# A change to a kernel

A Trainium2 kernel in Tile. Each change is traced through the code before it is run; then its result is given, and at the end why.

## The inputs

From the reference program:

~~~python
D_MODEL = 1024
BATCH = 1
SEQ = 256
DEPTH = 4
GRID_W = 64
CTX_LEN = 256
N_MIXERS = 3
D_FF = 4 * D_MODEL
EPS = 1e-6
GLA_HEADS = 4
GLA_KEY_DIM = D_MODEL // 2
GLA_VAL_DIM = D_MODEL
GLA_DK = GLA_KEY_DIM // GLA_HEADS
GLA_DV = GLA_VAL_DIM // GLA_HEADS
GLA_RANK = 16
GLA_TAU = 16.0
GLA_CHUNK = 64
CONV_WIDTH = 31
CONV_PAD = CONV_WIDTH // 2
ATTN_HEAD_DIM = 64
ATTN_Q_HEADS = D_MODEL // ATTN_HEAD_DIM
ATTN_KV_HEADS = 4
ATTN_GROUP = ATTN_Q_HEADS // ATTN_KV_HEADS
ATTN_Q_DIM = ATTN_Q_HEADS * ATTN_HEAD_DIM
ATTN_KV_DIM = ATTN_KV_HEADS * ATTN_HEAD_DIM
ATTN_BLOCK = 128
ATTN_SCALE = ATTN_HEAD_DIM ** -0.5
ROPE_THETA = 10000.0
N_GLA = (DEPTH + 2) // 3
N_CONV = (DEPTH + 1) // 3
N_ATTN = DEPTH // 3
kernel_name = "hybrid_gla_conformer_gqa_dit_trunk"
_drawn_inputs = setup_inputs
def setup_inputs(seed: int = 0) -> dict:
    key = jax.random.key(seed)
    ks = iter(jax.random.split(key, 40))
    D = D_MODEL
    def nrm(shape, scale):
        return jax.random.normal(next(ks), shape, jnp.float32) * scale
    return {
        "x": nrm((BATCH, SEQ, D), 1.0),
        "c": nrm((BATCH, D), 1.0),
        "ctx": nrm((BATCH, CTX_LEN, D), 1.0),
        "c_ctx": nrm((D,), 1.0),
        "w_mod": nrm((DEPTH, D, 6 * D), 0.5 * D ** -0.5),
        "b_mod": nrm((DEPTH, 6 * D), 0.01),
        "g_norm_mix": 1.0 + nrm((DEPTH, D), 0.02),
        "g_norm_mlp": 1.0 + nrm((DEPTH, D), 0.02),
        "w_mlp_in": nrm((DEPTH, D, D_FF), D ** -0.5),
        "w_mlp_out": nrm((DEPTH, D_FF, D), D_FF ** -0.5),
        "gla_w_in": nrm((N_GLA, D, 2 * GLA_KEY_DIM + 2 * GLA_VAL_DIM), D ** -0.5),
        "gla_w_g1": nrm((N_GLA, 2, D, GLA_RANK), D ** -0.5),
        "gla_w_g2": nrm((N_GLA, 2, GLA_RANK, GLA_KEY_DIM), GLA_RANK ** -0.5),
        "gla_b_g": nrm((N_GLA, 2, GLA_KEY_DIM), 0.1),
        "gla_g_head": 1.0 + nrm((N_GLA, GLA_DV), 0.02),
        "gla_w_out": nrm((N_GLA, GLA_VAL_DIM, D), GLA_VAL_DIM ** -0.5),
        "conv_w_pw1": nrm((N_CONV, D, 2 * D), D ** -0.5),
        "conv_b_pw1": nrm((N_CONV, 2 * D), 0.01),
        "conv_w_dw": nrm((N_CONV, CONV_WIDTH, D), CONV_WIDTH ** -0.5),
        "conv_b_dw": nrm((N_CONV, D), 0.01),
        "conv_ln_g": 1.0 + nrm((N_CONV, D), 0.02),
        "conv_ln_b": nrm((N_CONV, D), 0.01),
        "conv_w_pw2": nrm((N_CONV, D, D), D ** -0.5),
        "conv_b_pw2": nrm((N_CONV, D), 0.01),
        "attn_w_qkv": nrm((N_ATTN, D, ATTN_Q_DIM + 2 * ATTN_KV_DIM), D ** -0.5),
        "attn_g_q": 1.0 + nrm((N_ATTN, ATTN_HEAD_DIM), 0.02),
        "attn_g_k": 1.0 + nrm((N_ATTN, ATTN_HEAD_DIM), 0.02),
        "attn_w_out": nrm((N_ATTN, ATTN_Q_DIM, D), ATTN_Q_DIM ** -0.5),
    }
def setup_inputs(seed=0):
    import zlib
    import numpy as np
    out = dict(_drawn_inputs(seed))
    spreads = {}
    factors = {'g_norm_mix': 5.015,
     'g_norm_mlp': 3.285,
     'gla_b_g': 4.385,
     'gla_g_head': 8.0,
     'conv_b_pw1': 48.187,
     'conv_b_dw': 40.055,
     'conv_ln_g': 52.841,
     'conv_ln_b': 200.0,
     'conv_b_pw2': 64.0,
     'attn_g_q': 27.93,
     'attn_g_k': 31.069}
    for name, (base, spread) in spreads.items():
        noise = np.random.default_rng([zlib.crc32(name.encode()), seed]).standard_normal(out[name].shape)
        drawn = base * np.exp(spread * noise) if base else spread * noise
        out[name] = __import__('jax').numpy.asarray(drawn.astype(out[name].dtype))
    for name, factor in factors.items():
        out[name] = (out[name] * factor).astype(out[name].dtype)
    return out
~~~

## The kernel

This version passes the check below. Parts that the changes do not touch are left out, as marked.

~~~python
from contextlib import ExitStack
import concourse.bass as bass
import concourse.tile as tile
from concourse import mybir
from concourse._compat import with_exitstack
F32 = mybir.dt.float32
FR = mybir.dt.float32r
U8 = mybir.dt.uint8
ACTF = mybir.ActivationFunctionType
ALU = mybir.AluOpType
AX = mybir.AxisListType
P = 128
D = 1024
KD = 8
T = 512
N_CTX = 256
EPS = 1e-6
CH = 64
TAPS = 31
PAD = 15
HEAD_SCALE = 128.0 ** -0.5
ATT_SCALE = 0.125
TAU = 16.0
EXP_LN = "natural_log_exp_and_others"
C_GMIX, C_GMLP, C_BMOD = 0, 32, 64
C_BG = C_BMOD + 192
C_GH = C_BG + 16
C_BPW1 = C_GH + 4
C_BDW = C_BPW1 + 16
C_LNG = C_BDW + 8
C_LNB = C_LNG + 8
# ... lines 32 to 38 stand in the diff
    nc = tc.nc
    cst = ctx.enter_context(tc.tile_pool(name="cst", bufs=1))
    wp = ctx.enter_context(tc.tile_pool(name="wp", bufs=1))
    ap_ = ctx.enter_context(tc.tile_pool(name="acts", bufs=1))
    sm = ctx.enter_context(tc.tile_pool(name="small", bufs=1))
    pp = ctx.enter_context(tc.tile_pool(name="pp", bufs=1, space=bass.MemoryType.PSUM))
    act = nc.scalar.activation
    stt = nc.vector.scalar_tensor_tensor
# ... lines 47 to 58 stand in the diff
    par = cst.tile([P, N_PAR], F32, name="par")
    ident = cst.tile([P, P], F32, name="ident")
# ... lines 61 to 73 stand in the diff
    nc.sync.dma_start(out=cs, in_=io["cs"])
    nc.sync.dma_start(out=par, in_=io["par"])
    nc.sync.dma_start(out=ident, in_=io["ident"])
    def load_x():
        for k in range(KD):
            nc.sync.dma_start(out=x[:, k], in_=io["xt"][k])
# ... lines 80 to 113 stand in the diff
        hi = alloc(name="hi", dt=FR)
        act(out=hi[:, cols], in_=src, func=ACTF.Copy)
        lo = alloc(name="lo", dt=FR)
        tt(out=lo[:, cols], in0=src, in1=hi.bitcast(F32)[:, cols], op=ALU.subtract)
        return hi, lo
    def htile(name="h", dt=F32):
        return ap_.tile([P, T], dt, tag="h", name=name, bufs=16)
    def mm3(o, w, wsl, a, cols, first, last):
        wh, wl = w
        ah, al = a
        mm(out=o, lhsT=wh[:, wsl], rhs=ah[:, cols], start=first, stop=False)
        mm(out=o, lhsT=wh[:, wsl], rhs=al[:, cols], start=False, stop=False)
        mm(out=o, lhsT=wl[:, wsl], rhs=ah[:, cols], start=False, stop=last)
    def project(srcs, acts, cols, done, first=3):
        n = 0
        while n < len(srcs):
            many = first if n == 0 else 1
# ... lines 131 to 144 stand in the diff
                tok = slice(t * P, t * P + P)
                for i in range(2):
                    k = 2 * kk + i
                    ah, al = acts[k]
                    ws = slice(i * T, i * T + T)
# ... lines 150 to 167 stand in the diff
        for j in range(4):
            o = 16 * b + 4 * j
# ... lines 170 to 186 stand in the diff
        r = sm.tile([P, 64], F32, tag="rs_r", name="rs_r", bufs=3)[:, 0:n]
        act(out=r, in_=v, func=ACTF.Ln)
        act(out=r, in_=r, func=ACTF.Exp, scale=-0.5)
        a = sm.tile([P, 64], F32, tag="rs_a", name="rs_a", bufs=2)[:, 0:n]
        tt(out=a, in0=r, in1=r, op=ALU.mult)
# ... lines 192 to 205 stand in the diff
                   start=q == 0, stop=q == len(srcs) - 1)
        return ps
    def norm(gain, shift, streams=(0, 1)):
        lo_c, hi_c = streams[0] * N_CTX, streams[-1] * N_CTX + N_CTX
        cols = slice(lo_c, hi_c)
        acc = st("acc")
        for k in range(KD):
            if k == 0:
                act(out=acc[:, cols], in_=x[:, k, cols], func=ACTF.Square)
            else:
                sq = tmp("sq")
                act(out=sq[:, cols], in_=x[:, k, cols], func=ACTF.Square)
                tt(out=acc[:, cols], in0=acc[:, cols], in1=sq[:, cols], op=ALU.add)
        blocks = range(lo_c // P, hi_c // P)
        s = sums([acc], blocks)
        rs = spread(rsqrt(s[:, 0:len(blocks)], len(blocks), 1.0 / D), blocks)
        h = []
        for k in range(KD):
            u = tmp("u")
            hi, lo = htile("hhi", FR), htile("hlo", FR)
# ... lines 226 to 240 left out
    def mlp(i, streams=(0, 1)):
        cols = slice(streams[0] * N_CTX, streams[-1] * N_CTX + N_CTX)
# ... lines 243 to 254 left out
        def g_out(g):
            project([io["w_mlp_out"][i, 8 * g + m] for m in range(8)], [s_of[g, k] for k in range(8)],
                    cols, lambda m, p: residual(m, p, gate, streams), first=1)
        g_in(0)
        for g in range(1, 4):
            g_in(g)
            g_out(g - 1)
        g_out(3)
    def gla(i, j, last):
        h = norm(amix[i], modt[i][:, 0:8])
        qs = slice(N_CTX, T) if last else slice(0, T)
        q0 = qs.start
        oblk = (2, 3) if last else (0, 1, 2, 3)
# ... lines 268 to 281 stand in the diff
        z1 = hd("z1s")
        act(out=z1, in_=zp, func=ACTF.Copy)
        v = {}
        def v_group(cg):
            def done(ps):
                for t in range(4):
                    v[t, cg] = st("v")
# ... lines 289 to 299 stand in the diff
                m = tmp("gm")
                ts(out=m, in0=ps, scalar1=bg, scalar2=0.0, op0=ALU.add, op1=ALU.min)
                act(out=a, in_=a, func=ACTF.Exp, scale=-1.0)
                act(out=a, in_=a, func=ACTF.Ln, bias=1.0)
                tt(out=m, in0=m, in1=a, op=ALU.subtract)
                b = st("lg")
                rev = slice(None) if d == 0 else slice(None, None, -1)
                nc.vector.tensor_tensor_scan(out=b[:, rev], data0=mask, data1=m[:, rev], initial=0.0,
                                             op0=ALU.mult, op1=ALU.add)
                lg[d, hh] = b
        qk = {}
        def qk_head(hh):
            def dq(m, p):
                qk["q", hh] = p
            def dk(m, p):
                qk["k", hh] = p
            project([io["gla_q"][j, hh]], h, qs, dq, first=1)
            project([io["gla_k"][j, hh]], h, full, dk, first=1)
        rt = {}
        def r_tiles(ms):
            def done(n, p):
                rt[ms[n]] = st("r")
                act(out=rt[ms[n]][:, qs], in_=p[:, qs], func=ACTF.Silu)
# ... lines 323 to 329 stand in the diff
                b = lg[d, hh]
                e = hd("e")
                act(out=e, in_=b, func=ACTF.Exp, scale=1.0 / TAU)
                act(out=b, in_=b, func=ACTF.Exp, scale=-1.0 / TAU)
                ev = e.rearrange("p (c t) -> p c t", t=CH)
                el = ev[:, :, CH - 1:CH] if d == 0 else ev[:, :, 0:1]
                eb = sm.tile([P, 8, 1], F32, tag="eb", name="eb", bufs=4)
                nc.vector.tensor_copy(out=eb, in_=el)
                dec = sm.tile([P, 4], F32, tag="dec", name="dec", bufs=4)
                tt(out=dec, in0=eb[:, 0::2, 0], in1=eb[:, 1::2, 0], op=ALU.mult)
                qb = hd("qb")
                stt(out=qb[:, qs], in0=qp_[:, qs], scalar=HEAD_SCALE, in1=e[:, qs], op0=ALU.mult, op1=ALU.mult)
# ... lines 342 to 344 left out
                tt(out=kd.rearrange("p (c t) -> p c t", t=CH), in0=kb.rearrange("p (c t) -> p c t", t=CH),
                   in1=eb.to_broadcast([P, 8, CH]), op=ALU.mult)
                c1, c2 = (0, 1) if d == 0 else (1, 0)
                def half(tl, c, lo=0):
                    return tl.rearrange("p (b c t) -> p b c t", c=2, t=CH)[:, lo:, c]
                qx = e
                o0 = q0 // P
                ebv = eb.rearrange("p (b c) o -> p b c o", c=2)
                act(out=half(qx, c1, o0), in_=half(qb, c1, o0), func=ACTF.Copy)
                tt(out=half(qx, c2, o0), in0=half(qb, c2, o0),
                   in1=ebv[:, o0:, c1].to_broadcast([P, 4 - o0, CH]), op=ALU.mult)
                kx = b
# ... lines 357 to 363 stand in the diff
                act(out=kt[:, 0:3 * P], in_=pt[:, 0:3 * P], func=ACTF.Copy)
# ... lines 365 to 374 stand in the diff
                        stt(out=s, in0=prev, scalar=dec[:, bl:bl + 1], in1=ps[:, 0:256],
                            op0=ALU.mult, op1=ALU.add)
# ... lines 377 to 385 stand in the diff
                for w, o0 in ((lo_, 0), (hi_, CH)):
                    mm(out=a_ps[o0:o0 + CH, o0:o0 + CH], lhsT=kf[:, w], rhs=qf[:, w], start=True, stop=True)
                    mm(out=a_ps[o0:o0 + CH, P:P + CH], lhsT=kr[:, w], rhs=qr[:, w], start=True, stop=True)
                mm(out=a_ps[0:CH, CH:P], lhsT=kdf[:, lo_], rhs=qf[:, hi_], start=True, stop=True)
                mm(out=a_ps[CH:P, 0:CH], lhsT=kdr[:, hi_], rhs=qr[:, lo_], start=True, stop=True)
                a = ap_.tile([P, P], F32, tag="a", name="a", bufs=2)
                tt(out=a, in0=a_ps[:, 0:P], in1=twice, op=ALU.mult)
                for o0 in (0, CH):
                    w = slice(o0, o0 + CH)
                    nc.vector.copy_predicated(out=a[w, w], mask=upper[w], data=a_ps[w, P:P + CH])
                for eh in range(2):
                    o = op[eh][:, t0:t0 + P]
                    sl = slice(P * eh, P * eh + P)
                    hs = sf.get(bl), sr.get(bl)
                    seq = [(v[bl, hh // 2][:, 256 * (hh % 2) + P * eh:256 * (hh % 2) + P * eh + P], a)]
                    if hs[0] is not None:
                        seq.append((hs[0][:, sl], qxf[:, t0:t0 + P]))
                    if hs[1] is not None:
# ... lines 404 to 416 stand in the diff
                y = tmp("y")
# ... lines 418 to 436 stand in the diff
        h = norm(amix[i], modt[i][:, 0:8])
        full = slice(0, T)
        cv = {}
        def glu(c):
            got = {}
            def done(n, p):
                if n == 0:
                    got["a"] = p
                else:
                    sg = tmp("sg")
                    act(out=sg, in_=p, func=ACTF.Sigmoid, bias=par[:, C_BPW1 + 8 + c:C_BPW1 + 9 + c])
                    u = st("u")
                    stt(out=u, in0=got["a"], scalar=par[:, C_BPW1 + c:C_BPW1 + c + 1], in1=sg,
                        op0=ALU.add, op1=ALU.mult)
                    got["u"] = u
            project([io["conv_pw1"][c], io["conv_pw1"][8 + c]], h, full, done, first=2)
            return got["u"]
        taps = [PAD] + [w for w in range(TAPS) if w != PAD]
        def spans(w):
            s = w - PAD
# ... lines 457 to 498 stand in the diff
            act(out=sq, in_=cv[c], func=ACTF.Square)
            us[c] = sq
            for b in range(4):
                mm(out=sps[:, b:b + 1], lhsT=cv[c][:, b * P:b * P + P], rhs=ones,
                   start=n == 0 and b == 0, stop=n == 7 and b == 3)
            if n == 0:
                sq_acc = st("sq_acc")
                nc.vector.tensor_copy(out=sq_acc, in_=sq)
            else:
                tt(out=sq_acc, in0=sq_acc, in1=sq, op=ALU.add)
        s2 = sums([sq_acc], range(4))
        mean = sm.tile([P, 4], F32, tag="ln_m", name="ln_m")
        ts(out=mean, in0=sps[:, 0:4], scalar1=1.0 / D, scalar2=None, op0=ALU.mult)
        var = sm.tile([P, 4], F32, tag="ln_v", name="ln_v")
        tt(out=var, in0=mean, in1=mean, op=ALU.mult)
        stt(out=var, in0=s2[:, 0:4], scalar=1.0 / D, in1=var, op0=ALU.mult, op1=ALU.subtract)
# ... lines 515 to 521 stand in the diff
            tt(out=cv[c], in0=cv[c], in1=ms, op=ALU.subtract)
            act(out=cv[c], in_=cv[c], func=ACTF.Silu, scale=par[:, C_LNG + c:C_LNG + c + 1],
                bias=par[:, C_LNB + c:C_LNB + c + 1])
            y.append(split(cv[c], htile))
        nc.scalar.preload_act_table_set(EXP_LN)
        def done(m, p):
            t = tmp("pw2")
            act(out=t, in_=p, func=ACTF.Identity, bias=par[:, C_BPW2 + m:C_BPW2 + m + 1])
            residual(m, t, modt[i][:, 16:24], (0, 1))
# ... lines 531 to 536 stand in the diff
        def heads(ps, a, n, t, r):
            q = tmp("qh")[:, 0:n * 64]
            q3 = q.rearrange("p (h e) -> p h e", e=64)
            tt(out=q3, in0=ps.rearrange("p (h e) -> p h e", e=64), in1=r.unsqueeze(2).to_broadcast([P, n, 64]),
               op=ALU.mult)
            if t < 2:
                tt(out=q3, in0=q3, in1=gqk[:, a].unsqueeze(1).to_broadcast([P, n, 64]), op=ALU.mult)
                return q
            w = tmp("qw")[:, 0:n * 64]
            w3 = w.rearrange("p (h e) -> p h e", e=64)
            for hf in range(2):
                o, s = slice(32 * hf, 32 * hf + 32), slice(32 - 32 * hf, 64 - 32 * hf)
                tt(out=w3[:, :, o], in0=q3[:, :, s],
                   in1=ropeg[:, 1, a, t - 2, o].unsqueeze(1).to_broadcast([P, n, 32]), op=ALU.mult)
            tt(out=q3, in0=q3, in1=ropeg[:, 0, a, t - 2].unsqueeze(1).to_broadcast([P, n, 64]), op=ALU.mult)
            tt(out=q, in0=q, in1=w, op=ALU.add)
            return q
        def rstd(ps, n, col0):
            ss = sm.tile([P, 32], F32, tag="ss", name="ss", bufs=2)[:, 0:4 * n]
            for t in range(4):
                sq = tmp("qsq")[:, 0:n * 64]
                act(out=sq, in_=ps[t][:, col0:col0 + n * 64], func=ACTF.Square)
                nc.vector.tensor_reduce(out=ss[:, t * n:t * n + n], in_=sq.rearrange("p (h e) -> p h e", e=64),
                                        axis=AX.X, op=ALU.add)
            return rsqrt(ss, 4 * n, 1.0 / 64)
# ... lines 562 to 575 stand in the diff
                    act(out=kt[c][:, t * P:t * P + P], in_=tp[:, c * P:c * P + P], func=ACTF.Copy)
        def done_q(cg):
            def done(ps):
# ... lines 579 to 585 stand in the diff
                        act(out=qt[4 * cg + c][:, t * P:t * P + P], in_=tp[:, c * P:c * P + P], func=ACTF.Copy)
            return done
# ... lines 588 to 657 stand in the diff
    import numpy as np
    f = {k: np.asarray(v) for k, v in inputs.items()}
    assert all(v.dtype == np.float32 for v in f.values())
    def units(w):
        k, m = w.shape
        return w.reshape(k // 1024, 8, P, m // P, P).transpose(0, 3, 2, 1, 4).reshape(-1, P, 1024)
    def units_tm(w):
        return w.reshape(4, 2, P, -1, T).transpose(3, 0, 2, 1, 4).reshape(-1, 4, P, 1024)
    def cols(v):
        return v.reshape(-1, P).T
    a = {}
    xt = np.concatenate([f["ctx"][0], f["x"][0]], axis=0).T
    a["xt"] = xt.reshape(KD, P, T)
    cs = np.zeros((P, KD, 32), np.float32)
# ... lines 672 to 674 left out
    taps = f["conv_w_dw"][0].reshape(TAPS, KD, P).transpose(2, 1, 0).reshape(P, KD * TAPS)
# ... lines 676 to 706 left out
def kernel(**inputs):
# ... lines 708 to 712 left out
    io = {k: nc.dram_tensor(f"in_{k}", v.shape, mybir.dt.from_np(v.dtype), kind="ExternalInput").ap()
# ... lines 714 to 719 left out
~~~

## The check

Each version is built for the chip and then run in the instruction-level simulator with its race detector on. The run must end, and the outputs must be finite and agree with the reference within bounds. A version can fail by a data race, a semaphore race, a deadlock, NaN or inf, wrong values, a read of memory that it has not written, or a refusal by the build. The simulator fills memory that was never written with NaN and refuses most reads of bytes that still belong to an earlier tile. Tile gives a tile its slot at its first write; tiles of one tag take their slots in the order in which the code first writes them, while other ready work may be reordered; a deadlock over slots is found when the kernel is built.

## Change 1, to the kernel above

~~~diff
--- before.py
+++ after.py
@@ -32,7 +32,12 @@
 C_BPW2 = C_LNB + 8
 C_TAP = C_BPW2 + 8
 N_PAR = C_TAP + 8 * TAPS
-PE_CONV = (5, 6)
+N_BANK = {"pj": 3, "ox": 1, "w": 2, "nr": 1, "md": 1}
+N_BUF = {"raw": 3, "whi": 4, "wlo": 4, "mod": 2}
+PE_CONV = (5, 6, 7)
+DVE_TAPS = 11
+N_ST = 37
+LAG = 2
 CONV_ORDER = (0, 1, 2, 3, 4, 5, 6, 7)
 @with_exitstack
 def kernel_body(ctx: ExitStack, tc: tile.TileContext, io, out, depth=8):
@@ -47,12 +52,16 @@
     tt = nc.vector.tensor_tensor
     ts = nc.vector.tensor_scalar
     mm = nc.tensor.matmul
-    def bank(name="ps"):
-        return pp.tile([P, T], F32, tag="ps", name=name, bufs=8)
+    def bank(name, tag):
+        return pp.tile([P, T], F32, tag=tag, name=name, bufs=N_BANK[tag])
+    turn = [0]
+    def dense(name="ps"):
+        turn[0] += 1
+        return bank(name, ("pj", "pj", "pj", "ox")[turn[0] % 4])
     def tmp(name="tmp", w=T):
         return ap_.tile([P, w], F32, tag="tmp", name=name, bufs=4)
     def st(name="st", dt=F32):
-        return ap_.tile([P, T], dt, tag="st", name=name, bufs=36)
+        return ap_.tile([P, T], dt, tag="st", name=name, bufs=N_ST)
     hd = st
     x = cst.tile([P, KD, T], F32, name="x")
     cs = cst.tile([P, KD, 32], F32, name="cs")
@@ -61,13 +70,8 @@
     ones = cst.tile([P, 1], F32, name="ones")
     avg = cst.tile([P, P], F32, name="avg")
     eps = cst.tile([P, 1], F32, name="eps")
-    mask = cst.tile([P, T], F32, name="mask")
     upper = cst.tile([P, CH], U8, name="upper")
     twice = cst.tile([P, P], F32, name="twice")
-    g2w = cst.tile([P, 2, 2, P], F32, name="g2w")
-    rope = cst.tile([P, 2, 2, 32], F32, name="rope")
-    gqk = cst.tile([P, 2, 64], F32, name="gqk")
-    ropeg = cst.tile([P, 2, 2, 2, 64], F32, name="ropeg")
     modt = [cst.tile([P, 48, 2], F32, name=f"mod{i}") for i in range(4)]
     amix = [cst.tile([P, 8, 2], F32, name=f"amix{i}") for i in range(4)]
     amlp = [cst.tile([P, 8, 2], F32, name=f"amlp{i}") for i in range(4)]
@@ -80,34 +84,28 @@
     nc.vector.memset(ones, 1.0)
     nc.vector.memset(avg, 1.0 / P)
     nc.vector.memset(eps, EPS)
-    nc.vector.memset(mask, 1.0)
-    nc.vector.memset(mask.rearrange("p (c t) -> p c t", t=CH)[:, :, 0:1], 0.0)
     nc.vector.tensor_scalar(out=twice, in0=ident, scalar1=1.0, scalar2=None, op0=ALU.add)
     act(out=cs, in_=cs, func=ACTF.Silu)
     nc.scalar.preload_act_table_set(EXP_LN)
     def load_late():
-        nc.sync.dma_start(out=g2w, in_=io["g2w"])
         up = sm.tile([P, CH], F32, tag="up", name="up")
         nc.sync.dma_start(out=up, in_=io["upper"])
         nc.vector.tensor_copy(out=upper, in_=up)
-        nc.sync.dma_start(out=rope, in_=io["rope"])
-        nc.sync.dma_start(out=gqk, in_=io["gqk"])
-        for a in range(2):
-            for t in range(2):
-                for hf in range(2):
-                    o = slice(32 * hf, 32 * hf + 32)
-                    tt(out=ropeg[:, 0, a, t, o], in0=gqk[:, a, o], in1=rope[:, 0, t], op=ALU.mult)
-                    w = slice(32 - 32 * hf, 64 - 32 * hf)
-                    stt(
-                        out=ropeg[:, 1, a, t, o], in0=gqk[:, a, w], scalar=-1.0 if hf == 0 else 1.0,
-                        in1=rope[:, 1, t], op0=ALU.mult, op1=ALU.mult,
-                    )
+    fill = []
+    rate = [1]
+    def filler(n=1):
+        for _ in range(n):
+            if fill:
+                fill.pop(0)()
+    def drain():
+        while fill:
+            fill.pop(0)()
     def unit(ap):
-        raw = wp.tile([P, 1024], F32, tag="raw", name="raw", bufs=3)
+        raw = wp.tile([P, 1024], F32, tag="raw", name="raw", bufs=N_BUF["raw"])
         nc.sync.dma_start(out=raw, in_=ap)
-        hi = wp.tile([P, 1024], FR, tag="whi", name="whi", bufs=4)
+        hi = wp.tile([P, 1024], FR, tag="whi", name="whi", bufs=N_BUF["whi"])
         act(out=hi, in_=raw, func=ACTF.Copy)
-        lo = wp.tile([P, 1024], FR, tag="wlo", name="wlo", bufs=4)
+        lo = wp.tile([P, 1024], FR, tag="wlo", name="wlo", bufs=N_BUF["wlo"])
         tt(out=lo, in0=raw, in1=hi.bitcast(F32), op=ALU.subtract)
         return hi, lo
     def split(src, alloc, cols=slice(0, T)):
@@ -131,14 +129,15 @@
             group = list(range(n, min(n + many, len(srcs))))
             n += len(group)
             ws = [unit(srcs[m]) for m in group]
-            ps = [bank() for _ in group]
+            ps = [dense() for _ in group]
             for k in range(KD):
                 for w, p in zip(ws, ps):
                     mm3(p[:, cols], w, slice(k * P, k * P + P), acts[k], cols, k == 0, k == KD - 1)
             for m, p in zip(group, ps):
                 done(m, p)
+                filler(rate[0])
     def project_tm(srcs, acts, tiles, done):
-        ps = {t: bank() for t in tiles}
+        ps = {t: dense() for t in tiles}
         for kk in range(4):
             wh, wl = unit(srcs[kk])
             for t in tiles:
@@ -150,18 +149,22 @@
                     mm(out=ps[t], lhsT=ah[:, tok], rhs=wh[:, ws], start=k == 0, stop=False)
                     mm(out=ps[t], lhsT=al[:, tok], rhs=wh[:, ws], start=False, stop=False)
                     mm(out=ps[t], lhsT=ah[:, tok], rhs=wl[:, ws], start=False, stop=k == KD - 1)
+            filler(rate[0])
         done(ps)
-    def mod_block(i, b):
-        ps = bank("modps")
-        for n, k in ((n, k) for n in range(2) for k in range(KD)):
-            raw = wp.tile([P, 1024], F32, tag="mod", name="modraw", bufs=2)
-            nc.sync.dma_start(out=raw, in_=io["w_mod"][i, b, n, k])
-            for j in range(4):
-                mm(out=ps[32 * j:32 * j + 32, 256 * n:256 * n + 256], lhsT=cs[:, k],
-                   rhs=raw[:, j * 256:j * 256 + 256], start=k == 0, stop=k == KD - 1)
+    staging = ("mod", "raw", "whi", "wlo")
+    def mod_chunk(i, b, n, k, got, tag):
+        if n == 0 and k == 0:
+            got["ps"] = bank("modps", "md")
+        ps = got["ps"]
+        raw = wp.tile([P, 1024], F32, tag=tag, name="modraw", bufs=N_BUF[tag])
+        nc.sync.dma_start(out=raw, in_=io["w_mod"][i, b, n, k])
+        for j in range(4):
+            mm(out=ps[32 * j:32 * j + 32, 256 * n:256 * n + 256], lhsT=cs[:, k],
+               rhs=raw[:, j * 256:j * 256 + 256], start=k == 0, stop=k == KD - 1)
+    def mod_end(i, b, got):
         sb = tmp("modsb")
-        act(out=sb, in_=ps, func=ACTF.Copy)
-        pt = bank("modpt")
+        act(out=sb, in_=got["ps"], func=ACTF.Copy)
+        pt = bank("modpt", "w")
         for q in range(4):
             nc.tensor.transpose(pt[:, q * P:q * P + P], sb[:, q * P:q * P + P], ident)
         v = pt.rearrange("p (q j r) -> p j q r", q=4, j=4)
@@ -170,17 +173,25 @@
             tt(out=modt[i][:, o:o + 4, :], in0=v[:, j, :, 0:2],
                in1=par[:, C_BMOD + 48 * i + o:C_BMOD + 48 * i + o + 4].unsqueeze(2).to_broadcast([P, 4, 2]),
                op=ALU.add)
+        if b == 0:
+            mod_gain(amix[i], i, 1, C_GMIX)
+        if b == 2:
+            mod_gain(amlp[i], i, 4, C_GMLP)
+    def mod_steps(i, blocks=(0, 1, 2), tags=("mod",)):
+        steps = []
+        for b in blocks:
+            got = {}
+            for n in range(2):
+                for k in range(KD):
+                    tag = tags[len(steps) % len(tags)]
+                    steps.append(lambda b=b, n=n, k=k, got=got, tag=tag: mod_chunk(i, b, n, k, got, tag))
+            last = steps.pop()
+            steps.append(lambda last=last, b=b, got=got: (last(), mod_end(i, b, got)))
+        return steps
     def mod_gain(dst, i, chunk, gcol):
         stt(out=dst, in0=modt[i][:, 8 * chunk:8 * chunk + 8, :], scalar=1.0,
             in1=par[:, gcol + 8 * i:gcol + 8 * i + 8].unsqueeze(2).to_broadcast([P, 8, 2]),
             op0=ALU.add, op1=ALU.mult)
-    def mod(i, blocks=(0, 1, 2)):
-        for b in blocks:
-            mod_block(i, b)
-            if b == 0:
-                mod_gain(amix[i], i, 1, C_GMIX)
-            if b == 2:
-                mod_gain(amlp[i], i, 4, C_GMLP)
     def rsqrt(src, n, scale, var=None):
         v = sm.tile([P, 64], F32, tag="rs_v", name="rs_v", bufs=2)[:, 0:n]
         ts(out=v, in0=src, scalar1=scale, scalar2=EPS, op0=ALU.mult, op1=ALU.add)
@@ -192,14 +203,14 @@
         stt(out=a, in0=a, scalar=-0.5, in1=v, op0=ALU.mult, op1=ALU.mult)
         stt(out=r, in0=a, scalar=1.5, in1=r, op0=ALU.add, op1=ALU.mult)
         return r
-    def spread(cols, blocks):
-        ps = bank("rows")
+    def spread(cols, blocks, tag="nr"):
+        ps = bank("rows", tag)
         for n, b in enumerate(blocks):
             mm(out=ps[:, b * P:b * P + P], lhsT=cols[:, n:n + 1].to_broadcast([P, P]), rhs=ident,
                start=True, stop=True)
         return ps
     def sums(srcs, blocks):
-        ps = bank("sums")
+        ps = bank("sums", "w")
         for n, b in enumerate(blocks):
             for q, s in enumerate(srcs):
                 mm(out=ps[:, n:n + 1], lhsT=s[:, b * P:b * P + P], rhs=ones,
@@ -268,14 +279,14 @@
         full = slice(0, T)
         graw = sm.tile([P, KD, 32], F32, tag="graw", name="graw")
         nc.sync.dma_start(out=graw, in_=io["gla_g1"][j])
-        gh = wp.tile([P, KD, P], FR, tag="whi", name="gh", bufs=4)
-        gl = wp.tile([P, KD, P], FR, tag="wlo", name="gl", bufs=4)
+        gh = wp.tile([P, KD, P], FR, tag="whi", name="gh", bufs=N_BUF["whi"])
+        gl = wp.tile([P, KD, P], FR, tag="wlo", name="gl", bufs=N_BUF["wlo"])
         gb = graw.unsqueeze(2).to_broadcast([P, KD, 4, 32])
         for k in range(KD):
             act(out=gh[:, k].rearrange("p (c r) -> p c r", c=4), in_=gb[:, k], func=ACTF.Copy)
             tt(out=gl[:, k].rearrange("p (c r) -> p c r", c=4), in0=gb[:, k],
                in1=gh.bitcast(F32)[:, k].rearrange("p (c r) -> p c r", c=4), op=ALU.subtract)
-        zp = bank("z1")
+        zp = dense("z1")
         gw = (gh.rearrange("p k m -> p (k m)"), gl.rearrange("p k m -> p (k m)"))
         for k in range(KD):
             mm3(zp, gw, slice(k * P, k * P + P), h[k], full, k == 0, k == KD - 1)
@@ -289,11 +300,17 @@
                     act(out=v[t, cg], in_=ps[t], func=ACTF.Copy)
             project_tm([io["gla_v"][j, cg, kk] for kk in range(4)], h, range(4), done)
         lg = {}
-        def gates(hh):
-            for d in range(2):
-                ps = bank("zg")
-                mm(out=ps, lhsT=g2w[32 * hh:32 * hh + 32, j, d], rhs=z1[32 * hh:32 * hh + 32],
+        g2w = st("g2w").rearrange("p (d m) -> p d m", m=P)
+        nc.sync.dma_start(out=g2w[:, 0:2], in_=io["g2w"][:, j])
+        mask = st("mask")
+        nc.vector.memset(mask, 1.0)
+        nc.vector.memset(mask.rearrange("p (c t) -> p c t", t=CH)[:, :, 0:1], 0.0)
+        def gates(d):
+            zs = [bank("zg", tag) for tag in ("w", "w", "nr", "ox")]
+            for hh, ps in enumerate(zs):
+                mm(out=ps, lhsT=g2w[32 * hh:32 * hh + 32, d], rhs=z1[32 * hh:32 * hh + 32],
                    start=True, stop=True)
+            for hh, ps in enumerate(zs):
                 bg = par[:, C_BG + 8 * j + 4 * d + hh:C_BG + 8 * j + 4 * d + hh + 1]
                 a = tmp("ga")
                 act(out=a, in_=ps, func=ACTF.Abs, bias=bg)
@@ -323,7 +340,7 @@
             project([io["gla_r"][j, m] for m in ms], h, qs, done, first=1)
             nc.scalar.preload_act_table_set(EXP_LN)
         y_of = {}
-        def head(hh):
+        def prep(hh):
             qp_, kp_ = qk["q", hh], qk["k", hh]
             dirs = []
             for d in range(2):
@@ -357,7 +374,7 @@
                 act(out=half(kx, c2), in_=half(kd, c2), func=ACTF.Copy)
                 tt(out=half(kx, c1), in0=half(kd, c1), in1=ebv[:, :, c2].to_broadcast([P, 4, CH]), op=ALU.mult)
                 order = (0, 1, 2, 3) if d == 0 else (1, 0, 3, 2)
-                pt = bank("kxT")
+                pt = bank("kxT", "w")
                 for n, bl in enumerate(order[:3]):
                     nc.tensor.transpose(pt[:, n * P:n * P + P], kx[:, bl * P:bl * P + P], ident)
                 kt = st("kt")
@@ -365,10 +382,10 @@
                 states = {}
                 prev = None
                 for n, bl in enumerate(order[:3]):
-                    ps = bank("sps")
+                    ps = bank("sps", "w")
                     mm(out=ps[:, 0:256], lhsT=kt[:, n * P:n * P + P],
                        rhs=v[bl, hh // 2][:, 256 * (hh % 2):256 * (hh % 2) + 256], start=True, stop=True)
-                    s = ap_.tile([P, 256], F32, tag="state", name="state", bufs=7)
+                    s = ap_.tile([P, 256], F32, tag="state", name="state", bufs=12)
                     if prev is None:
                         nc.vector.tensor_copy(out=s, in_=ps[:, 0:256])
                     else:
@@ -377,9 +394,13 @@
                     prev = s
                     states[order[n + 1]] = s
                 dirs.append((qb, kb, kd, qx, states))
-            op = [bank("o0"), bank("o1")]
+            dirs_of[hh] = dirs
+        dirs_of, o_of = {}, {}
+        def core(hh):
+            dirs = dirs_of.pop(hh)
+            op = [bank("o0", "nr"), bank("o1", "md")]
             for bl in oblk:
-                a_ps = bank("a")
+                a_ps = bank("a", "w")
                 t0 = bl * P
                 lo_, hi_ = slice(t0, t0 + CH), slice(t0 + CH, t0 + P)
                 (qf, kf, kdf, qxf, sf), (qr, kr, kdr, qxr, sr) = dirs
@@ -404,13 +425,18 @@
                         seq.append((hs[1][:, sl], qxr[:, t0:t0 + P]))
                     for n, (l_, r_) in enumerate(seq):
                         mm(out=o, lhsT=l_, rhs=r_, start=n == 0, stop=n == len(seq) - 1)
+            o_of[hh] = [st("o"), st("o")]
+            for eh in range(2):
+                act(out=o_of[hh][eh][:, qs], in_=op[eh][:, qs], func=ACTF.Copy)
+        def finish(hh):
+            op = o_of.pop(hh)
             sqs = []
             for eh in range(2):
                 sq = tmp("osq")
                 act(out=sq[:, qs], in_=op[eh][:, qs], func=ACTF.Square)
                 sqs.append(sq)
             s = sums(sqs, oblk)
-            rs = spread(rsqrt(s[:, 0:len(oblk)], len(oblk), 1.0 / 256), oblk)
+            rs = spread(rsqrt(s[:, 0:len(oblk)], len(oblk), 1.0 / 256), oblk, "w")
             for eh in range(2):
                 r = rt[2 * hh + eh]
                 tt(out=r[:, qs], in0=r[:, qs], in1=rs[:, qs], op=ALU.mult)
@@ -418,19 +444,25 @@
                 stt(out=y[:, qs], in0=op[eh][:, qs], scalar=par[:, C_GH + 2 * j + eh:C_GH + 2 * j + eh + 1],
                     in1=r[:, qs], op0=ALU.mult, op1=ALU.mult)
                 y_of[2 * hh + eh] = split(y[:, qs], htile, qs)
+        gates(0)
+        gates(1)
         v_group(0)
         v_group(1)
-        for hh in range(4):
-            gates(hh)
-        r_tiles([0, 1, 2, 3, 4, 5, 6, 7])
+        r_tiles([0, 1, 2, 3])
         qk_head(0)
+        prep(0)
+        qk_head(1)
+        drain()
         for hh in range(4):
             if hh < 3:
-                qk_head(hh + 1)
-            head(hh)
+                prep(hh + 1)
+            core(hh)
+            if hh < 2:
+                qk_head(hh + 2)
+            if hh == 1:
+                r_tiles([4, 5, 6, 7])
+            finish(hh)
         streams = (1,) if last else (0, 1)
-        if i == 0:
-            mod(0, (1, 2))
         project([io["gla_out"][j, m] for m in range(8)], [y_of[k] for k in range(8)], qs,
                 lambda m, p: residual(m, p, modt[i][:, 16:24], streams))
     def conv(i):
@@ -457,42 +489,51 @@
             return max(0, -s), min(N_CTX, N_CTX - s), s
         def depthwise(c, u):
             bdw = par[:, C_BDW + c:C_BDW + c + 1]
-            acc = st("cv")
             u3 = u.rearrange("p (z t) -> p z t", z=2)
-            a3 = acc.rearrange("p (z t) -> p z t", z=2)
-            if c in PE_CONV:
-                ps = bank("cvps")
-                p3 = ps.rearrange("p (z t) -> p z t", z=2)
-                for n, w in enumerate(taps):
-                    dg = sm.tile([P, P], F32, tag="dg", name="dg", bufs=4)
-                    nc.gpsimd.tensor_scalar(
-                        out=dg, in0=ident, scalar1=par[:, C_TAP + c * TAPS + w:C_TAP + c * TAPS + w + 1],
-                        scalar2=None, op0=ALU.mult)
-                    lo, hi, s = spans(w)
-                    mm(out=p3[:, :, lo:hi], lhsT=dg, rhs=u3[:, :, lo + s:hi + s],
-                       start=n == 0, stop=n == TAPS - 1)
-                act(out=acc, in_=ps, func=ACTF.Identity, bias=bdw)
-            else:
-                for n, w in enumerate(taps):
-                    wt = par[:, C_TAP + c * TAPS + w:C_TAP + c * TAPS + w + 1]
-                    lo, hi, s = spans(w)
-                    if n == 0:
-                        ts(out=acc, in0=u, scalar1=wt, scalar2=bdw, op0=ALU.mult, op1=ALU.add)
-                    else:
-                        stt(out=a3[:, :, lo:hi], in0=u3[:, :, lo + s:hi + s], scalar=wt, in1=a3[:, :, lo:hi],
-                            op0=ALU.mult, op1=ALU.add)
-            return acc
+            got = {}
+            def tap(w):
+                return par[:, C_TAP + c * TAPS + w:C_TAP + c * TAPS + w + 1]
+            def on_pe(n, w):
+                if n == 0:
+                    got["ps"] = bank("cvps", "w")
+                dg = sm.tile([P, P], F32, tag="dg", name="dg", bufs=4)
+                nc.gpsimd.tensor_scalar(out=dg, in0=ident, scalar1=tap(w), scalar2=None, op0=ALU.mult)
+                lo, hi, s = spans(w)
+                mm(out=got["ps"].rearrange("p (z t) -> p z t", z=2)[:, :, lo:hi], lhsT=dg,
+                   rhs=u3[:, :, lo + s:hi + s], start=n == 0, stop=n == TAPS - 1)
+                if n == TAPS - 1:
+                    cv[c] = st("cv")
+                    act(out=cv[c], in_=got["ps"], func=ACTF.Identity, bias=bdw)
+            def on_dve(n, w):
+                lo, hi, s = spans(w)
+                if n == 0:
+                    cv[c] = st("cv")
+                    ts(out=cv[c], in0=u, scalar1=tap(w), scalar2=bdw, op0=ALU.mult, op1=ALU.add)
+                else:
+                    a3 = cv[c].rearrange("p (z t) -> p z t", z=2)
+                    stt(out=a3[:, :, lo:hi], in0=u3[:, :, lo + s:hi + s], scalar=tap(w), in1=a3[:, :, lo:hi],
+                        op0=ALU.mult, op1=ALU.add)
+            f = on_pe if c in PE_CONV else on_dve
+            return [lambda n=n, w=w: f(n, w) for n, w in enumerate(taps)]
         us = {}
-        for c in CONV_ORDER:
+        todo = []
+        for n, c in enumerate(CONV_ORDER):
             us[c] = glu(c)
+            todo += depthwise(c, us[c]) if c not in PE_CONV else []
+            for _ in range(DVE_TAPS if n else 0):
+                if todo:
+                    todo.pop(0)()
         nc.scalar.preload_act_table_set(EXP_LN)
-        for c in CONV_ORDER:
-            cv[c] = depthwise(c, us[c])
-        ps = bank("mean0")
+        pe_todo = [f for c in PE_CONV for f in depthwise(c, us[c])]
+        while todo or pe_todo:
+            for q in (todo, pe_todo):
+                if q:
+                    q.pop(0)()
+        ps = bank("mean0", "nr")
         mm(out=ps, lhsT=avg, rhs=cv[CONV_ORDER[0]], start=True, stop=True)
         m0 = st("m0")
         act(out=m0, in_=ps, func=ACTF.Copy)
-        sps = bank("lnsum")
+        sps = bank("lnsum", "pj")
         for n, c in enumerate(CONV_ORDER):
             tt(out=cv[c], in0=cv[c], in1=m0, op=ALU.subtract)
             sq = tmp("lnsq")
@@ -515,7 +556,7 @@
         r = rsqrt(var, 4, 1.0)
         tt(out=mean, in0=mean, in1=r, op=ALU.mult)
         rs = spread(r, range(4))
-        ms = spread(mean, range(4))
+        ms = spread(mean, range(4), "ox")
         y = []
         for c in range(KD):
             tt(out=cv[c], in0=cv[c], in1=rs, op=ALU.mult)
@@ -531,6 +572,18 @@
         project([io["conv_pw2"][m] for m in range(8)], y, full, done)
     def attn(i):
         h = norm(amix[i], modt[i][:, 0:8])
+        gqk = sm.tile([P, 2, 64], F32, name="gqk")
+        nc.sync.dma_start(out=gqk, in_=io["gqk"])
+        rope = sm.tile([P, 2, 2, 32], F32, name="rope")
+        nc.sync.dma_start(out=rope, in_=io["rope"])
+        ropeg = st("ropeg").rearrange("p (x a t e) -> p x a t e", x=2, a=2, t=2)
+        for a in range(2):
+            for t in range(2):
+                for hf in range(2):
+                    o, w = slice(32 * hf, 32 * hf + 32), slice(32 - 32 * hf, 64 - 32 * hf)
+                    tt(out=ropeg[:, 0, a, t, o], in0=gqk[:, a, o], in1=rope[:, 0, t], op=ALU.mult)
+                    stt(out=ropeg[:, 1, a, t, o], in0=gqk[:, a, w], scalar=-1.0 if hf == 0 else 1.0,
+                        in1=rope[:, 1, t], op0=ALU.mult, op1=ALU.mult)
         qt = [st("qt") for _ in range(8)]
         kt = [st("ktT") for _ in range(4)]
         vt = {}
@@ -562,14 +615,14 @@
         def done_kv(ps):
             r = rstd(ps, 4, 0)
             for t in range(4):
-                vt[t] = ap_.tile([P, 256], F32, tag="state", name="vt", bufs=7)
+                vt[t] = ap_.tile([P, 256], F32, tag="state", name="vt", bufs=12)
                 act(out=vt[t], in_=ps[t][:, 256:512], func=ACTF.Copy)
                 kn = heads(ps[t][:, 0:256], 1, 4, t, r[:, t * 4:t * 4 + 4])
                 kn2 = tmp("kn2")
                 act(out=kn2.rearrange("p (h z e) -> p h z e", z=2, e=64),
                     in_=kn.rearrange("p (h e) -> p h e", e=64).unsqueeze(2).to_broadcast([P, 4, 2, 64]),
                     func=ACTF.Copy)
-                tp = bank("kT")
+                tp = bank("kT", "w")
                 for c in range(4):
                     nc.tensor.transpose(tp[:, c * P:c * P + P], kn2[:, c * P:c * P + P], ident)
                 for c in range(4):
@@ -579,7 +632,7 @@
                 r = rstd(ps, 8, 0)
                 for t in range(4):
                     qn = heads(ps[t], 0, 8, t, r[:, t * 8:t * 8 + 8])
-                    tp = bank("qT")
+                    tp = bank("qT", "w")
                     for c in range(4):
                         nc.tensor.transpose(tp[:, c * P:c * P + P], qn[:, c * P:c * P + P], ident)
                     for c in range(4):
@@ -588,70 +641,98 @@
         project_tm([io["attn_qkv"][2, kk] for kk in range(4)], h, range(4), done_kv)
         for cg in range(2):
             project_tm([io["attn_qkv"][cg, kk] for kk in range(4)], h, range(4), done_q(cg))
-        y = {}
+        y = [(htile("yh", FR), htile("yl", FR)) for _ in range(8)]
         ev = [0]
-        def group(kv, z):
-            nk = 2 if z == 0 else 4
-            pT = [[st("pT") for _ in range(nk)] for _ in range(2)]
-            for hp in range(2):
-                for t in range(2):
-                    q0 = z * N_CTX + t * P
-                    sc = [bank("sc"), bank("sc")]
-                    for par_ in range(2):
-                        rows = slice(64 * par_, 64 * par_ + 64)
-                        mm(out=sc[par_][:, 0:nk * P], lhsT=qt[2 * kv + hp][rows, q0:q0 + P],
-                           rhs=kt[kv][rows, 0:nk * P], start=True, stop=True)
-                    for par_ in range(2):
-                        s = sc[par_][:, 0:nk * P]
-                        mx = sm.tile([P, 1], F32, tag="mx", name="mx", bufs=4)
-                        nc.vector.tensor_reduce(out=mx, in_=s, axis=AX.X, op=ALU.max)
-                        ts(out=mx, in0=mx, scalar1=-ATT_SCALE, scalar2=None, op0=ALU.mult)
-                        p = hd("p")[:, 0:nk * P]
-                        sm_ = sm.tile([P, 1], F32, tag="smx", name="smx", bufs=4)
-                        act(out=p, in_=s, func=ACTF.Exp, scale=ATT_SCALE, bias=mx, accum_out=sm_)
-                        nc.vector.reciprocal(out=sm_, in_=sm_)
-                        ts(out=p, in0=p, scalar1=sm_, scalar2=None, op0=ALU.mult)
-                        tp = bank("pTp")
-                        for c in range(nk):
-                            nc.tensor.transpose(tp[:, c * P:c * P + P], p[:, c * P:c * P + P], ident)
-                        c0 = hp * 256 + t * P
-                        for c in range(nk):
-                            ev[0] += 1
-                            if ev[0] % 2:
-                                act(out=pT[par_][c][:, c0:c0 + P], in_=tp[:, c * P:c * P + P], func=ACTF.Copy)
-                            else:
-                                nc.vector.tensor_copy(out=pT[par_][c][:, c0:c0 + P], in_=tp[:, c * P:c * P + P])
-            o = bank("o")
-            for c in range(nk):
-                for par_ in range(2):
-                    mm(out=o[64 * par_:64 * par_ + 64], lhsT=vt[c][:, kv * 64:kv * 64 + 64], rhs=pT[par_][c],
-                       start=c == 0, stop=c == nk - 1)
-            cols = slice(z * N_CTX, z * N_CTX + N_CTX)
-            for hp in range(2):
-                k = 2 * kv + hp
-                if k not in y:
-                    y[k] = (htile("yh", FR), htile("yl", FR))
-                hi, lo = y[k]
-                src = o[:, hp * 256:hp * 256 + 256]
-                act(out=hi[:, cols], in_=src, func=ACTF.Copy)
-                tt(out=lo[:, cols], in0=src, in1=hi.bitcast(F32)[:, cols], op=ALU.subtract)
-        for kv in range(4):
-            for z in (1, 0):
-                group(kv, z)
-        project([io["attn_out"][m] for m in range(8)], [y[k] for k in range(8)], slice(0, T),
+        def evac(dst, src):
+            ev[0] += 1
+            if ev[0] % 2:
+                act(out=dst, in_=src, func=ACTF.Copy)
+            else:
+                nc.vector.tensor_copy(out=dst, in_=src)
+        def scores(q0, hp, nk, den):
+            kv = hp // 2
+            sc = [dense("sc"), dense("sc")]
+            for b in range(2):
+                rows = slice(64 * b, 64 * b + 64)
+                mm(out=sc[b][:, 0:nk * P], lhsT=qt[hp][rows, q0:q0 + P], rhs=kt[kv][rows, 0:nk * P],
+                   start=True, stop=True)
+            ps = []
+            for b in range(2):
+                s = sc[b][:, 0:nk * P]
+                mx = sm.tile([P, 1], F32, tag="mx", name="mx", bufs=8)
+                nc.vector.tensor_reduce(out=mx, in_=s, axis=AX.X, op=ALU.max)
+                ts(out=mx, in0=mx, scalar1=-ATT_SCALE, scalar2=None, op0=ALU.mult)
+                p = st("p")
+                n = (2 * hp + b) % 8
+                act(out=p[:, 0:nk * P], in_=s, func=ACTF.Exp, scale=ATT_SCALE, bias=mx,
+                    accum_out=den[:, n:n + 1])
+                ps.append(p)
+            return ps
+        def values(ps, hp, nk, o):
+            kv = hp // 2
+            pts = []
+            for p in ps:
+                tp = bank("pTp", "w")
+                for c in range(nk):
+                    nc.tensor.transpose(tp[:, c * P:c * P + P], p[:, c * P:c * P + P], ident)
+                pT = st("pT")
+                evac(pT[:, 0:nk * P], tp[:, 0:nk * P])
+                pts.append(pT)
+            for b in range(2):
+                n = (2 * hp + b) % 8
+                for c in range(nk):
+                    mm(out=o[:, n * 64:n * 64 + 64], lhsT=pts[b][:, c * P:c * P + P],
+                       rhs=vt[c][:, kv * 64:kv * 64 + 64], start=c == 0, stop=c == nk - 1)
+        def heads_out(q0, half, o, den):
+            nc.vector.reciprocal(out=den, in_=den)
+            on = tmp("on")
+            tt(out=on.rearrange("p (h e) -> p h e", e=64), in0=o.rearrange("p (h e) -> p h e", e=64),
+               in1=den.unsqueeze(2).to_broadcast([P, 8, 64]), op=ALU.mult)
+            tp = bank("oT", "w")
+            for c in range(4):
+                nc.tensor.transpose(tp[:, c * P:c * P + P], on[:, c * P:c * P + P], ident)
+            for c in range(4):
+                hi, lo = y[4 * half + c]
+                src = tp[:, c * P:c * P + P]
+                act(out=hi[:, q0:q0 + P], in_=src, func=ACTF.Copy)
+                tt(out=lo[:, q0:q0 + P], in0=src, in1=hi.bitcast(F32)[:, q0:q0 + P], op=ALU.subtract)
+        items = [(t, half, n) for half in range(2) for t in (2, 3, 0, 1) for n in range(4)]
+        acc = {}
+        pend = []
+        def second(item, ps):
+            t, half, n = item
+            o, den = acc[t, half]
+            values(ps, 4 * half + n, 2 if t < 2 else 4, o)
+            if n == 3:
+                heads_out(t * P, half, o, den)
+        for num, item in enumerate(items):
+            t, half, n = item
+            if n == 0:
+                acc[t, half] = (bank("o", ("nr", "md")[num // 4 % 2]),
+                                sm.tile([P, 8], F32, tag="den", name="den", bufs=3))
+            pend.append((item, scores(t * P, 4 * half + n, 2 if t < 2 else 4, acc[t, half][1])))
+            if len(pend) > LAG:
+                second(*pend.pop(0))
+        while pend:
+            second(*pend.pop(0))
+        project([io["attn_out"][m] for m in range(8)], y, slice(0, T),
                 lambda m, p: residual(m, p, modt[i][:, 16:24], (0, 1)))
-    mod_block(0, 0)
-    mod_gain(amix[0], 0, 1, C_GMIX)
     load_x()
+    for f in mod_steps(0, (0,), staging):
+        f()
     load_late()
     steps = [
         lambda: gla(0, 0, False), lambda: mlp(0), lambda: conv(1), lambda: mlp(1),
         lambda: attn(2), lambda: mlp(2), lambda: gla(3, 1, True), lambda: mlp(3, (1,)),
     ]
     for n in range(depth):
+        if n == 0:
+            fill.extend(mod_steps(0, (1, 2)))
+        rate[0] = 2 if n == 0 else 1
+        if n in (1, 3, 5) and depth > n + 1:
+            fill.extend(mod_steps((n + 1) // 2))
         steps[n]()
-        if n % 2 == 0 and n < 6 and depth > n + 1:
-            mod(n // 2 + 1)
+        drain()
     for k in range(KD):
         nc.sync.dma_start(out=out[k], in_=x[:, k, N_CTX:T] if depth == 8 else x[:, k])
 def layout(inputs):
~~~

### Trace

1. Hunks in order.
- Constants: bank tags `pj` 3, `ox` 1, `w` 2, `nr` 1, `md` 1; `N_ST = 37`, `LAG = 2`, `PE_CONV` gains 7.
- `bank` takes a tag; `dense` rotates pj/pj/pj/ox; tag `st` goes from 36 to 37.
- `cst` loses `mask`, `g2w`, `rope`, `gqk`, `ropeg`; `load_late` shrinks; `fill`, `filler` and `drain` are added.
- The modulation is cut into steps on bank `md`; `spread` and `sums` get tags.
- `gla`: `g2w` and `mask` move to `st`; `gates` runs by direction; `head` becomes `prep`, `core`, `finish`; tag `state` goes from 7 to 12.
- `conv`: taps are queued and interleaved.
- `attn`: `gqk` and `rope` move to `small`, `ropeg` to `st`; scores and values are pipelined; `mx` gets 8 buffers, `smx` goes, `den` comes with 3.
- The driver fills and drains.

2. PSUM space. The tags sum to 3+1+2+1+1 = 8 banks of 2 KiB, and no `bank(` call without a tag is left in the shown code. PSUM fits.

3. Can `r_tiles([4, 5, 6, 7])` block on q and k of head 3, which stay in PSUM until `prep(3)`? Ox is taken when `turn % 4 == 3`. In `gla(0)`: z1 takes turn 1, the v groups 2-9, the first r tiles 10-13, head 0 14-15, head 1 16-17, head 2 18-19, head 3 20-21. Turns 20 and 21 are both pj. The r tiles take 22 (pj), 23 (ox), 24 and 25 (pj), so one pj bank and ox stay free to recycle. `gla(0)` ends on turn 33; conv adds 24, attn 12+64+8 = 84 and each mlp presumably 64, so `gla(3)` starts at 1 mod 4 and head 3 takes 1 and 2 mod 4, again pj. No cycle.

4. Slots of `st` in `gla`. After `prep(0)`: v 8, r 4, lg 6, and e, qb, kb, kd twice = 8 (kb and kd are made in lines left out), 26 in all. `prep(1)` peaks at 34 with one `kt` and ends at 32; the two `o` tiles make 34. `core(0)` then frees 8. The peak of 34 is under 37. `state` needs 6+6 = 12, exactly its count.

5. Does `split(y[:, qs], htile, qs)` in `finish(0)` wait for ever for an `h` slot? All 16 are held until `qk_head(3)` and the second `r_tiles`. Between them no `tmp` is written in the shown lines, so only two of four `tmp` slots sit in `y`, and `prep(2)`, `core(1)`, `qk_head(3)` and `r_tiles` can proceed ahead of that split. The four heads then write 4·2·2 = 16 `h` tiles. Closed by the order `r_tiles([4, 5, 6, 7])` before `finish(1)`.

6. Modulation. Block 0 runs before `gla(0)` reads `modt[0][:, 0:8]`; blocks 1 and 2 end at `drain()` before the loop, so `md` is free for `o1` and `modt[i][:, 16:24]` is written. Later layers are drained after each `steps[n]()`. Names and bytes have writers.

7. Gates: K=32 row tiles write four different banks, `("w", "w", "nr", "ox")`, as the Trainium skill's page on PSUM asks of different row tiles. `io["g2w"][:, j]` gives [P, 2, P], matching `g2w[:, 0:2]`; the unwritten half of that tile is never read.

8. Conv: `taps` begins with PAD, so the first tap writes the full width with `start`, and later taps add. 155 DVE taps are queued, 77 are popped in the glu loop, and the rest interleave with 93 PE taps. Every `cv[c]` is set before `mean0`. Clean.

9. Attn: n = (2·hp + b) % 8 covers 0 to 7 per half, so all of `den` is written before `reciprocal`. Each head's group in `o` runs from `start` to `stop` before the next one starts; a later `start` clears bits but not finished data. Head pairs 2c, 2c+1 land in `y[4 * half + c]`, correctly. PE reads `p` and `pT` only up to `nk * P`.

10. SBUF space. Per partition the change removes mask 2048, g2w 2048, rope 512, gqk 512, ropeg 2048 and smx 128: 7296 bytes. It adds one `st` 2048, five `state` 5120, gqk 512, rope 512, four `mx` 128 and `den` 96: 8416. Growth is 1120 bytes, so the total matters.

11. Total in bytes, with 32-byte padding.
- `cst`: x 16384, cs 1024, par, ident 512, ones 32, avg 512, eps 32, upper 64, twice 512, modt 1536, amix 256, amlp 256. For par, C_BG = 256, C_GH = 272, C_BPW1 = 276, C_BDW = 292, C_TAP = 324, N_PAR = 572, so 2288, padded to 2304. Sum 23424.
- `wp`: raw 12288, whi 16384, wlo 16384, mod 8192. Sum 53248.
- `acts`: tmp 8192, st 37·2048 = 75776, h 32768, a 1024, state 12288. Sum 130048.
- `small`: graw 1024, up 256, rs tags 7·256 = 1792, eb 128, dec 128, dg 2048, gqk 512, rope 512, ss 256, mx 256, den 96, ln_m and ln_v 64. Sum 7072.
- In all 213792.

12. The Trainium skill's page on SBUF gives 224 KiB active less 16 KiB of DMA scratch, about 208 KiB usable, which is 212992 bytes. The new total is 800 over. The earlier version comes to 212672, 320 under, which agrees with its passing, and 1120 exceeds 320. Without padding of the small tiles the total falls by roughly 400 and is still over. Tiles in lines left out could only add. The pools stay open together in one `ExitStack`, and each tag has its own slots, so no bytes are shared between them.

13. Weighing. Dependencies, banks, slots and values all close in the shown lines. The one disagreement is space: `N_ST = 37` together with `bufs=12` for `state` outgrows what leaving `cst` freed. Since allocation comes at the build, it would be met before anything runs. The doubt is that the page gives the usable size as approximate. The forecast is a refusal for lack of SBUF space.

Verdict before the run: the build refuses it (chance of passing: 36 in 100).

### Result

The version was refused by the build.

~~~text
ValueError: Not enough space for pool "small" with 6.90625 kb per partition, max_allocated=0 in MemoryType.SB. There was 5.96875 kb per partition left
  Pool allocated at kernel.py:48
  line 798, in kernel: kernel_body(tc, io, out)
~~~

## Trying a fix

Steps 10 to 12 found this fault. Pool "small" needs 6.90625 kb, which is 7072 bytes as in step 11, and 5.96875 kb or 6112 is left: 960 short. Cutting `N_ST = 37`, the line that overshoots, frees 2048 and keeps the new schedule.

~~~diff
--- before.py
+++ after.py
@@ -37,5 +37,5 @@
 PE_CONV = (5, 6, 7)
 DVE_TAPS = 11
-N_ST = 37
+N_ST = 36
 LAG = 2
 CONV_ORDER = (0, 1, 2, 3, 4, 5, 6, 7)
~~~

One `st` slot less leaves 8160 bytes for "small" against 7072, so 1088 stay free. The risk is a deadlock over `st`. In `gla` the count peaks at 34, in `prep(1)` and again in `prep(2)` even if the `o` tiles of head 0 are still held by `finish(0)`; `conv` and `attn` need fewer. Left-out lines, or an order fault in PSUM or `h` that the refusal hid, remain the doubt. Chance of passing: 85 in 100.

The patched version passed the check.

The run confirms that 36 `st` slots fit and cause no deadlock; the patched version was not run on a chip. The patch cures the fault for the check, giving up only the added `st` slot. "the line that overshoots" is too narrow: `bufs=12` and the growth of `small` count as well. The forecast's peak of 34 counts `kb` and `kd` from left-out lines. Moving `gqk` and `rope` from `small` into `st` would free 1024.

## Why change 1 failed

The rule is that the SBUF pools, open together, must fit one partition. The build enforces it; the Trainium skill's page on SBUF gives about 208 KiB usable on trn2. Here `small`, the last SBUF pool opened, met the shortage, since the pools before it still fitted. Before the change the sum came to 212672 bytes, within the space; moving `gqk` and `rope` from `cst` to `small` does not alter the sum.

On a chip. The build refuses this version, so no program exists and nothing reaches a chip.

The trace in hindsight. Steps 10 to 12 decided it. Step 11's total for `small` is exact, which also confirms the padding of small tiles.

Step 12 is false in its margins: "The new total is 800 over" should be 960, and "320 under" should be 160. With step 11's sums for the other three pools, 206720 bytes, and 6112 left, the space comes to 212832, not 212992; where the 160 bytes go is not printed.

Step 13 is false where it says that `N_ST = 37` with `bufs=12` "outgrows what leaving `cst` freed": both are 7168 bytes, and the net growth of 1120 is in `small`.

The result settles the doubt over the approximate usable size. Steps 4 and 5 rested partly on left-out lines; the patched version passed with 36 slots, above step 4's peak of 34.

To carry over. When a change moves tiles between pools and raises buffer counts in a nearly full SBUF, add every tag's slots times padded bytes over all open pools. A pool opened last can be refused for another pool's growth.
